# A change to a kernel

A Trainium2 kernel in raw Bass. Each change is traced through the code before it is run; then its result is given, and at the end why.

## The inputs

From the reference program:

~~~python
D_MODEL = 1024
BATCH = 1
SEQ = 256
DEPTH = 1
EPS = 1e-5
ROPE_THETA = 10000.0
GLA_HEADS = 4
GLA_DK = 64
GLA_DV = 128
GLA_GATE_RANK = 16
GLA_GATE_TEMP = 16.0
GLA_CHUNK = 64
GLA_QK = GLA_HEADS * GLA_DK
GLA_V = GLA_HEADS * GLA_DV
DIL_PAIRS = ((128, 1), (512, 4), (2048, 16))
DIL_GROUPS = 3
DIL_HEADS = 4
DIL_HEAD_DIM = 128
DIL_BLOCK = 128
DIL_W = DIL_GROUPS * DIL_HEADS * DIL_HEAD_DIM
DIL_OUT = DIL_HEADS * DIL_HEAD_DIM
N_BRANCHES = 2
MEM_LEN = 256
XATTN_HEADS = 4
XATTN_HEAD_DIM = 128
N_EXPERTS = 32
TOP_K = 4
D_FF = D_MODEL
SWIGLU_ALPHA = 1.702
SWIGLU_LIMIT = 7.0
MOE_BLOCK = 256
IN_SIZES = (GLA_QK, GLA_QK, GLA_V, GLA_V, GLA_GATE_RANK, DIL_W, DIL_W, DIL_W)
D_IN = 2 * GLA_QK + 2 * GLA_V + GLA_GATE_RANK + 3 * DIL_W
kernel_name = "hybrid_gla_dilated_moe_block"
~~~

The reference program's inputs, by name, type and shape:

~~~text
x: float32 [1, 256, 1024]
mem: float32 [1, 256, 1024]
positions: int32 [1, 256]
norm1_g: float32 [1, 1024]
w_in: float32 [1, 1024, 6160]
w_gla_a2: float32 [1, 16, 256]
b_gla_a2: float32 [1, 256]
gla_norm_g: float32 [1, 512]
w_branch_gla: float32 [1, 512, 1024]
w_branch_dil: float32 [1, 512, 1024]
w_branch_gate: float32 [1, 1024, 2048]
b_branch_gate: float32 [1, 2048]
w_mix_out: float32 [1, 1024, 1024]
norm2_g: float32 [1, 1024]
mem_norm_g: float32 [1, 1024]
w_xq: float32 [1, 1024, 512]
w_xkv: float32 [1, 1024, 1024]
w_xo: float32 [1, 512, 1024]
norm3_g: float32 [1, 1024]
w_router: float32 [1, 1024, 32]
b_router: float32 [1, 32]
w_gate: float32 [1, 32, 1024, 1024]
b_gate: float32 [1, 32, 1024]
w_up: float32 [1, 32, 1024, 1024]
b_up: float32 [1, 32, 1024]
w_down: float32 [1, 32, 1024, 1024]
b_down: float32 [1, 32, 1024]
final_norm_g: float32 [1024]
~~~

## The kernel

This version passes the check below. Parts that the changes do not touch are left out, as marked.

~~~python
from contextlib import ExitStack
import numpy as np
import concourse.bass as bass
from concourse import mybir
F32 = mybir.dt.float32
F16 = mybir.dt.float16
I32 = mybir.dt.int32
U32 = mybir.dt.uint32
ALU = mybir.AluOpType
ACT = mybir.ActivationFunctionType
AX = mybir.AxisListType.X
P = 128
T = 256
TT = T // P
D = 1024
C = D // P
M = 256
# ... lines 18 to 20 left out
DH = 128
NG = 3
NH = 4
SUB = 32
NSUB = P // SUB
E = 32
TOPK = 4
SLOTS = 64
EG = 4
GROUPS = E // EG
ROUNDS = T // SLOTS
LIMIT = 7.0
ALPHA = 1.702
NEG = -1.0e30
GLA_SCALE = DK ** -0.5
ATT_SCALE = DH ** -0.5
# ... lines 37 to 46 left out
HALVES += [f"mix{q}" for q in range(4)] + ["xv0", "xv1", "xq0", "xq1", "xo0", "xo1"]
HALF = UNIT
WS = 64.0
FILLS = ["vec"] + [f"x_T{i}" for i in range(4)] + ["q_g", "k_g", "alr", "v_g0", "v_g1", "r_g0", "r_g1", "lg"]
FILLS += [f"q_d{g}{a}" for g in range(NG) for a in range(2)] + ["bias", "cum"]
FILLS += [f"k_d{g}{a}" for g in range(NG) for a in range(2)]
for _h in range(GH):
    FILLS += [f"v_d{_h // 2}{_h % 2}", f"gs{_h}"]
FILLS += [f"m_T{i}" for i in range(4)] + ["v_d20", "v_d21", "go0", "go1"]
for _h in range(NH):
    FILLS += [f"s{_h}0", f"s{_h}1a", f"s{_h}1b", f"eg{2 * _h}", f"eg{2 * _h + 1}"]
    if _h == 0:
        FILLS += ["gt0", "gt1"]
    else:
        FILLS += [f"pt{_h - 1}{g}" for g in range(NG)]
    if _h == 2:
        FILLS += ["pv0"]
FILLS += ["xk0"] + [f"pt3{g}" for g in range(NG)] + ["pv1"]
# ... lines 65 to 71 stand in the diff
LAST_FILL = {k: k for k in HALVES if k in FILLS}
LAST_FILL.update({"gla0": "bg1", "dil0": "bd1", "gla1": "bg3", "dil1": "bd3", "xv1": "xv11", "xo0": "xo01", "xo1": "xo11"})
_N = FILLS.index("f_T0")
BANK = {f: i % BANKS if i < _N else (i - _N) % 4 for i, f in enumerate(FILLS)}
TURN = {f: sum(BANK[e] == BANK[f] for e in FILLS[:i]) for i, f in enumerate(FILLS)}
USES = [sum(BANK[f] == b for f in FILLS) for b in range(BANKS)]
def _program(nc, A, out):
    ctx = ExitStack()
    with ctx:
        def sb(name, shape, dt=F32):
            return ctx.enter_context(nc.sbuf_tensor(name, shape, dt))
        def sem(name):
            return ctx.enter_context(nc.semaphore(name))
# ... lines 85 to 88 left out
        reg_t = sb("reg_t", [P, C * T])
        reg_g = sb("reg_g", [P, 2 * C * T])
        reg_o = sb("reg_o", [P, 8 * T])
        reg_l = sb("reg_l", [P, 3072])
        ident = sb("ident", [P, P])
# ... lines 94 to 98 left out
        iota_s = sb("iota_s", [P, SLOTS])
        iota_e = sb("iota_e", [P, E])
        bT = sb("bT", [P, 2, C, E])
        g3 = sb("g3", [P, C])
        w_rt = sb("w_rt", [P, C, E])
        b_rt = sb("b_rt", [1, E])
        route = sb("route", [P, 3, TT, E])
        st = sb("st", [P, 64])
        ssq = sb("ssq", [P, 4, TT, 4])
        neg_half = sb("neg_half", [P, 4])
        over = sb("over", [P, 1], I32)
        place, gate, mask = route[:, 0], route[:, 1], route[:, 2]
        def region(r, at, *shape):
            n = int(np.prod(shape))
            v = r[:, at:at + n]
            if len(shape) == 1:
                return v
            names = "abcdef"[:len(shape)]
            return v.rearrange(f"p ({' '.join(names)}) -> p {' '.join(names)}",
                               **{k: s for k, s in zip(names[1:], shape[1:])})
# ... lines 119 to 122 left out
        vd = region(ring, at + 6144, TT, NG * NH * DH)
        brows = region(ring, at + 6144, 2, D)
        kS = region(ring, at + 9216, 2, TT, NSUB, P)
        S = region(ring, at + 11264, 2, 9 * P)
# ... lines 127 to 135 left out
        cut = [ring[:, (EARLY + i) * HALF:(EARLY + i + 1) * HALF].bitcast(F16)
               .rearrange("p (k n) -> p k n", k=2) for i in range(EARLY)]
        def parts(r, at, chunks):
            return r[:, at:at + chunks * T].bitcast(F16).rearrange("p (k c t) -> p k c t", k=2, c=chunks)
        def paired(u):
            return cut[u % EARLY].rearrange("p k (i c n) -> p k i c n", i=2, c=C)
        def rotary_cut(u, part, i):
            src = raw[u % EARLY].rearrange("p (c i n) -> p c i n", c=2 * C, i=2)
            dst = cut[u % EARLY].rearrange("p k (i c n) -> p k i c n", i=2, c=2 * C)
# ... lines 145 to 150 stand in the diff
        f = region(reg_m, 0, TT, C, P)
        out_sb = region(reg_m, 0, TT, D)
# ... lines 153 to 159 stand in the diff
        w_alr = region(reg_g, 2560, C, 16)
        w_alr16 = reg_g[:, 3968:4096].bitcast(F16).rearrange("p (k c n) -> p k c n", k=2, c=C)
# ... lines 162 to 169 stand in the diff
        g_sb = region(reg_g, 2048, C, SLOTS)
        sg_sb = region(reg_g, 2560, C, SLOTS)
        l_sb = region(reg_g, 3072, C, SLOTS)
        actT = region(reg_g, 3584, C, SLOTS)
        ogT = parts(reg_o, 0, 4)
        odT = parts(reg_o, 1024, 4)
        oxT = parts(reg_o, 0, 4)
        gateT = region(reg_o, 1024, T)
        qg = region(reg_l, 0, 2, T)
        kg = region(reg_l, 512, 2, T)
        vg = region(reg_l, 1024, TT, GH * P)
        qS = region(reg_l, 2048, 2, T)
        qX = region(reg_l, 2560, 2, P)
        kX = region(reg_l, 2816, 2, P)
        xq = region(reg_l, 0, NH, T)
        xk = region(reg_l, 1024, NH, M)
        xv = region(reg_l, 2048, TT, NH * DH)
        b_dn = region(reg_l, 0, D)
        gfin = region(reg_l, 1024, D)
        rows = region(reg_l, 0, P)
        pos_i = region(reg_l, 512, T).bitcast(I32)
        invf = region(reg_l, 768, 1)
        diff_i = region(reg_l, 1024, P).bitcast(I32)
        mod_i = region(reg_l, 1152, P).bitcast(I32)
        mod_f = region(reg_l, 1280, P)
        idx_u = region(reg_l, 2048, TT, 8).bitcast(U32)
        idx_f = region(reg_l, 2064, TT, TOPK)
# ... lines 197 to 208 stand in the diff
        gu_used, dn_used = sem("gu_used"), sem("dn_used")
        full = [sem(f"full{b}") for b in range(BANKS)]
        free = [sem(f"free{b}") for b in range(BANKS)]
        dve_chain, act_chain, pool_chain = sem("dve_chain"), sem("act_chain"), sem("pool_chain")
        norm_ss, norm_xn = sem("norm_ss"), sem("norm_xn")
        trig_in, trig_out = sem("trig_in"), sem("trig_out")
        mod_ready, masks_ready = sem("mod_ready"), sem("masks_ready")
        th_r, ln_ready, anchors, gla_exp, gla_qk, go_ss = (sem(n) for n in
            ("th_r", "ln_ready", "anchors", "gla_exp", "gla_qk", "go_ss"))
        s_ready, s_exp, s_prob, merged_sum, merged_ready = (sem(n) for n in
            ("s_ready", "s_exp", "s_prob", "merged_sum", "merged_ready"))
        xs_max, xs_exp, xs_prob = sem("xs_max"), sem("xs_exp"), sem("xs_prob")
        top_ready, top_exp, gate_ready, over_ready = (sem(n) for n in
            ("top_ready", "top_exp", "gate_ready", "over_ready"))
        sel_ready, selG_ready, gathered, xg_act, xg_dve, selT_full, selT_act, selT_dve = (sem(n) for n in
            ("sel_ready", "selG_ready", "gathered", "xg_act", "xg_dve", "selT_full", "selT_act", "selT_dve"))
        h_full, hs_act, hs_dve, T_full, g_ready, sg_ready, act_ready, y_full, y_ready, moe_chain = (sem(n) for n in
            ("h_full", "hs_act", "hs_dve", "T_full", "g_ready", "sg_ready", "act_ready", "y_full", "y_ready",
             "moe_chain"))
        root_asked, root_done = sem("root_asked"), sem("root_done")
        lin_chain, round_chain = sem("lin_chain"), sem("round_chain")
        acc_full, fin_ss, fin_ready, stored = sem("acc_full"), sem("fin_ss"), sem("fin_ready"), sem("stored")
        def take(eng, name):
            eng.wait_ge(full[BANK[name]], TURN[name] + 1)
            return pt[BANK[name]]
        def emptied(eng, name):
            eng.wait_ge(free[BANK[name]], TURN[name] + 1)
        def chain(eng, s):
            count = [0]
            def link(ins):
                count[0] += 1
                ins.then_inc(s, 1)
                eng.wait_ge(s, count[0])
# ... lines 242 to 254 left out
        for a in range(2):
# ... lines 256 to 262 left out
            SRC[f"xv{a}"] = w_xkv[:, :, 512 + a * 256:512 + (a + 1) * 256]
            for k, n in (("gla", 512), ("dil", 512), ("xo", 512), ("xq", 256)):
                SRC[f"{k}{a}"] = dense[k][:, :, a * n:(a + 1) * n]
        for q in range(4):
            SRC[f"mix{q}"] = dense["mix"][:, :, q * 256:(q + 1) * 256]
        for q in range(8):
            SRC[f"eg{q}"] = w_gate_br[:, :, q * 256:(q + 1) * 256]
# ... lines 270 to 278 stand in the diff
                with eng.Fori(1, ROUNDS) as r:
                    if eng.engine == nc.vector.engine:
                        next_round(eng, r)
                    with eng.Fori(0, GROUPS) as n:
                        body(n, r * GROUPS + n)
                eng.nop()
        @block.sync
        def _(sp):
# ... lines 287 to 331 left out
            def body(n, k):
# ... lines 333 to 337 left out
            sp.wait_ge(over_ready, 1)
# ... lines 339 to 351 left out
        def _(pool):
# ... lines 353 to 382 left out
            for i, k in enumerate(("b_gate", "b_up")):
                pool.dma_start(brows[0:E, i, :], A[k][0]).then_inc(ld_brows, 16)
# ... lines 385 to 387 left out
            pool.dma_start(g3[:], A["norm3_g"][0].rearrange("(p c) -> p c", c=C)).then_inc(ld_route, 16)
# ... lines 389 to 400 left out
            pool.dma_start(b_dn[0:E, :], A["b_down"][0]).then_inc(ld_late, 16)
# ... lines 402 to 408 left out
        def _(act):
# ... lines 410 to 414 left out
            def copy(dst, src):
                return act.activation(dst, src, ACT.Copy)
            def unscaled(dst, src):
                return act.activation(dst, src, ACT.Copy, scale=1 / WS)
            def free_bank(name):
                return free[BANK[name]]
            halves = [0]
            def cut_ahead(name, ahead=2):
                while halves[0] < min(HALVES.index(name) + ahead + 1, len(HALVES)):
                    u = halves[0]
                    halves[0] += 1
                    act.wait_ge(half_ld[u % EARLY], 16 * (u // EARLY + 1))
                    if u >= EARLY:
                        take(act, LAST_FILL[HALVES[u - EARLY]])
                    if HALVES[u][:3] in ("q_d", "k_d"):
                        for i in range(2):
                            dst, src = rotary_cut(u, 0, i)
                            ins = act.activation(dst, src, ACT.Copy, scale=WS)
                    else:
                        ins = act.activation(cut[u % EARLY][:, 0, :], raw[u % EARLY], ACT.Copy, scale=WS)
                    ins.then_inc(w_high, 1)
            def high(dst, src, scale):
                act.activation(dst, src, ACT.Copy, scale=scale).then_inc(x_high, 1)
# ... lines 438 to 441 left out
            def squares(norm, src, junk, t, part, n):
                act.activation(junk[:, t, part * n:(part + 1) * n], src[:, t, part * n:(part + 1) * n], ACT.Square,
                               accum_out=ssq[:, norm, t, part:part + 1]).then_inc(norm_ss, 1)
# ... lines 445 to 452 left out
            act.activation(w_alr16[:, 0], w_alr, ACT.Copy, scale=WS).then_inc(alr_cut, 1)
# ... lines 454 to 457 left out
            for name, dst in (("q_g", qg), ("k_g", kg)):
# ... lines 459 to 462 left out
                unscaled(dst.rearrange("p a b -> p (a b)"), b[:]).then_inc(free_bank(name), 1)
            b = take(act, "alr")
            act.wait_ge(consts, 9)
            act.activation(alr[0:16, :], b[0:16, 0:T], ACT.Copy, scale=1 / WS).then_inc(free_bank("alr"), 1)
# ... lines 467 to 470 left out
            for a in range(2):
                cut_ahead(f"v_g{a}")
                b = take(act, f"v_g{a}")
                unscaled(vg[:, :, a * 256:(a + 1) * 256], two_tiles(b)).then_inc(free_bank(f"v_g{a}"), 1)
# ... lines 475 to 487 left out
            copy(B.rearrange("p a b -> p (a b)"), b[:]).then_inc(free_bank("cum"), 1)
# ... lines 489 to 500 left out
            act.activation(qX, B[:, :, P:T], ACT.Exp).then_inc(gla_exp, 1)
# ... lines 502 to 506 left out
            for g in range(NG):
                for a in range(2):
# ... lines 509 to 511 left out
                    unscaled(vd[:, :, o:o + 256], two_tiles(b)).then_inc(free_bank(f"v_d{g}{a}"), 1)
# ... lines 513 to 526 left out
            def probs_T(hd):
                for g in range(2):
                    b = take(act, f"pt{hd}{g}")
                    copy(PT[:, hd % 2, g, :], b[:, 0:3 * P]).then_inc(free_bank(f"pt{hd}{g}"), 1)
            def branch_gates(q):
# ... lines 532 to 537 left out
                ins.then_inc(free_bank(f"eg{q}"), 1)
# ... lines 539 to 552 left out
            def x_keys(a):
                cut_ahead(f"xk{a}")
                b = take(act, f"xk{a}")
                unscaled(xk[:, 2 * a:2 * a + 2, :].rearrange("p a b -> p (a b)"), b[:])\
                    .then_inc(free_bank(f"xk{a}"), 1)
# ... lines 558 to 560 left out
            for q in range(4):
                if q % 2 == 0:
                    cut_ahead(f"dil{q // 2}")
# ... lines 564 to 567 left out
            for q in range(4):
                cut_ahead(f"mix{q}")
                emptied(act, f"mix{q}")
                for t in range(TT):
                    squares(2, h, xn, t, q, 256)
            cut_ahead("xv0")
            b = take(act, "xv0")
            unscaled(xv[:, :, 0:256], two_tiles(b)).then_inc(free_bank("xv0"), 1)
            for q in range(4):
                high_T("c_T", q, aT, vT[:, 16:24])
            cut_ahead("xv1")
            def x_values(t):
                b = take(act, f"xv1{t}")
                unscaled(xv[:, t, 256:512], b[:, 0:256]).then_inc(free_bank(f"xv1{t}"), 1)
            def x_queries(a):
# ... lines 583 to 628 stand in the diff
                    for i in range(2):
                        c = 2 * q + i
                        ins = act.activation(xg[:, c, :], pt[q][:, i * T:(i + 1) * T], ACT.Copy,
                                             scale=g3[:, c:c + 1])
                    ins.then_inc(xg_act, 1)
                for j in range(EG):
                    act.wait_ge(h_full, k * EG + (j + 1))
                    copy(hs[:, :, 0:64], pt[0][:].rearrange("p (q c) -> p c q", c=C)).then_inc(hs_act, 1)
                    if j == 0:
                        act.wait_ge(selT_full, 2 * k + 1)
                        copy(selT[:, 0:2].rearrange("p e t s -> p (e t s)"), pt[2][:]).then_inc(selT_act, 1)
                    for i in range(2):
                        act.wait_ge(g_ready, k * 2 * EG + (2 * j + i + 1))
                        act.activation(sg_sb[:, 4 * i:4 * i + 4, :], g_sb[:, 4 * i:4 * i + 4, :], ACT.Sigmoid,
                                       scale=ALPHA).then_inc(sg_ready, 1)
                    act.wait_ge(y_full, k * EG + (j + 1))
# ... lines 645 to 655 stand in the diff
            dve.wait_ge(round_chain, r + 1)
            dve.memset(st[:, 62:63], 0.0)
        @block.vector
        def _(dve):
            link = chain(dve, dve_chain)
# ... lines 661 to 665 left out
            def free_bank(name):
                return free[BANK[name]]
            squared, halves, highs = [0], [0], [0]
            def cut_ahead(name, ahead=2):
                while halves[0] < min(HALVES.index(name) + ahead + 1, len(HALVES)):
                    u = halves[0]
                    halves[0] += 1
                    dve.wait_ge(w_high, u + 1)
                    if HALVES[u][:3] in ("q_d", "k_d"):
                        for i in range(2):
                            dst, src = rotary_cut(u, 1, i)
                            ins = dve.scalar_tensor_tensor(dst, src, WS, rotary_cut(u, 0, i)[0],
                                                           ALU.mult, ALU.subtract)
                    else:
                        ins = dve.scalar_tensor_tensor(cut[u % EARLY][:, 1, :], raw[u % EARLY], WS,
                                                       cut[u % EARLY][:, 0, :], ALU.mult, ALU.subtract)
                    ins.then_inc(w_low, 1)
            def low(dst, src, scale, hi):
                highs[0] += 1
                dve.wait_ge(x_high, highs[0])
                return dve.scalar_tensor_tensor(dst, src, scale, hi, ALU.mult, ALU.subtract)
            def low_T(prefix, q, dst, gain):
# ... lines 688 to 693 left out
                ins.then_inc(free_bank(f"{prefix}{q}"), 1)
            def normed(norm, nparts, src, dst, at):
# ... lines 696 to 702 left out
                for t in range(TT):
                    dve.tensor_scalar(dst(t), src(t), st[:, at + t:at + t + 1], None, ALU.mult)\
                        .then_inc(norm_xn, 1)
# ... lines 706 to 709 left out
            dve.tensor_scalar(vT[:, 28:44], b[:, 28:44], 0.5, None, ALU.mult).then_inc(free_bank("vec"), 1)
# ... lines 711 to 746 left out
            for a in range(2):
# ... lines 748 to 751 left out
                dve.scalar_tensor_tensor(v, v, 1.0, b[:].rearrange("p (t n) -> p t n", t=TT), ALU.add, ALU.mult)\
                    .then_inc(free_bank(f"r_g{a}"), 1)
            b = take(dve, "lg")
            dve.wait_ge(ln_ready, 1)
            dve.scalar_tensor_tensor(la.rearrange("p a b -> p (a b)"), b[:], 0.0,
                                     lnz.rearrange("p a b -> p (a b)"), ALU.min, ALU.subtract)\
                .then_inc(free_bank("lg"), 1)
            def rotary(name, dst, before):
# ... lines 760 to 767 left out
                dve.tensor_tensor(dst[:, 1, :], rot[:, 0, 1, :], rot[:, 1, 0, :], ALU.add)\
                    .then_inc(free_bank(name), 1)
# ... lines 770 to 777 left out
            dve.tensor_copy(bT[:].rearrange("p a c e -> p (a c e)"), b[:]).then_inc(free_bank("bias"), 1)
# ... lines 779 to 802 left out
            for hd in range(GH):
# ... lines 804 to 807 left out
                dve.tensor_copy(scT[:, hd, 2 * P:3 * P], b[:, 2 * P:3 * P]).then_inc(free_bank(f"gs{hd}"), 1)
# ... lines 809 to 812 left out
            for t in range(TT):
# ... lines 814 to 820 left out
                ins.then_inc(free_bank(f"go{t}"), 1)
            maskf = masks[:].rearrange("p m s -> p (m s)")
            def scores(hd):
# ... lines 824 to 826 left out
                dve.tensor_tensor_reduce(out=S[:, i, 0:3 * P].rearrange("p (g s) -> p g s", g=NG),
                                         in0=b[:, 0:3 * P].rearrange("p (g s) -> p g s", g=NG),
                                         in1=masks[:, 1::2, :], scale=1.0, scalar=-3e38, op0=ALU.add, op1=ALU.max,
                                         accum_out=st[:, 32:33]).then_inc(free_bank(f"s{hd}0"), 1)
                b = take(dve, f"s{hd}1a")
                dve.tensor_tensor_reduce(out=S[:, i, 3 * P:7 * P], in0=b[:], in1=maskf[:, 0:4 * P], scale=1.0,
                                         scalar=-3e38, op0=ALU.add, op1=ALU.max, accum_out=st[:, 33:34])\
                    .then_inc(free_bank(f"s{hd}1a"), 1)
                b = take(dve, f"s{hd}1b")
                dve.tensor_tensor_reduce(out=S[:, i, 7 * P:9 * P], in0=b[:, 0:2 * P], in1=maskf[:, 4 * P:6 * P],
                                         scale=1.0, scalar=-3e38, op0=ALU.add, op1=ALU.max,
                                         accum_out=st[:, 34:35]).then_inc(free_bank(f"s{hd}1b"), 1)
# ... lines 839 to 849 left out
            def probs_T(hd):
                b = take(dve, f"pt{hd}2")
                dve.tensor_copy(PT[:, hd % 2, 2, :], b[:, 0:3 * P]).then_inc(free_bank(f"pt{hd}2"), 1)
            def out_low(name, dst, a):
                b = take(dve, name)
                low(dst[:, 1, 2 * a:2 * a + 2, :].rearrange("p a b -> p (a b)"), b[:], 1.0,
                    dst[:, 0, 2 * a:2 * a + 2, :].rearrange("p a b -> p (a b)")).then_inc(free_bank(name), 1)
# ... lines 857 to 871 left out
            for i in range(2):
                cut_ahead(f"gla{i}")
                for q in (2 * i, 2 * i + 1):
                    b = take(dve, f"bg{q}")
                    if q == 0:
                        emptied(dve, "eg7")
                    g0 = gates[:, 2 * q:2 * q + 2, :].rearrange("p a b -> p (a b)")
                    dve.scalar_tensor_tensor(g0, g0, 1.0, b[:], ALU.add, ALU.mult).then_inc(free_bank(f"bg{q}"), 1)
                cut_ahead(f"dil{i}")
                for q in (2 * i, 2 * i + 1):
# ... lines 882 to 884 left out
                    dve.scalar_tensor_tensor(g1, g1, 1.0, b[:], ALU.add, ALU.mult).then_inc(free_bank(f"bd{q}"), 1)
                    emptied(dve, f"bd{q}")
# ... lines 887 to 889 left out
            cut_ahead("xk1")
            for q in range(4):
                cut_ahead(f"mix{q}")
                b = take(dve, f"mix{q}")
                hh = h[:, :, q * 256:(q + 1) * 256]
                dve.scalar_tensor_tensor(hh, b[:].rearrange("p (t n) -> p t n", t=TT), 1 / WS, hh, ALU.mult, ALU.add)\
                    .then_inc(free_bank(f"mix{q}"), 1)
            normed(2, 4, lambda t: h[:, t, :], lambda t: xn[:, t, :], 4)
            cut_ahead("xv0")
            for q in range(4):
                low_T("c_T", q, aT, vT[:, 16:24])
            cut_ahead("xv1")
            def x_max(hd):
# ... lines 903 to 905 left out
                link(dve.reduce_max(m, b[:].rearrange("p (a b) -> p a b", a=2), AX))
                dve.tensor_scalar(st[:, 44 + 2 * i:46 + 2 * i], m, -ATT_SCALE, None, ALU.mult)\
                    .then_inc(xs_max, 1)
            def x_prob(hd):
                i = hd % 2
                dve.wait_ge(xs_exp, hd + 1)
# ... lines 912 to 923 stand in the diff
                    x_max(hd + 2)
# ... lines 925 to 931 stand in the diff
                    b = take(dve, f"xo{n}{t}")
                    hh = h[:, t, n * 512:(n + 1) * 512]
                    dve.scalar_tensor_tensor(hh, b[:], 1 / WS, hh, ALU.mult, ALU.add)\
# ... lines 935 to 944 stand in the diff
            for t in range(TT):
                ins = dve.max(top[:, t, :], logit[:, t, :])
            link(ins)
            for t in range(TT):
                ins = dve.max_index(idx_u[:, t, :], top[:, t, :], logit[:, t, :])
# ... lines 950 to 953 left out
            link(dve.tensor_tensor(hot, mid(iota_e[:], TT * TOPK), bc(idx_f.rearrange("p a b -> p (a b)"), E),
                                   ALU.is_equal))
            dve.reduce_sum(mask, hot.rearrange("p (t k) e -> p t e k", t=TT), AX).then_inc(gate_ready, 1)
            dve.wait_ge(top_exp, 2)
            link(dve.reciprocal(st[:, 54:56], st[:, 54:56]))
            link(dve.tensor_tensor(g4, g4, bc(st[:, 54:56], TOPK), ALU.mult))
            link(dve.tensor_tensor(hot_g, hot, bc(g4.rearrange("p a b -> p (a b)"), E), ALU.mult))
            dve.reduce_sum(gate, hot_g.rearrange("p (t k) e -> p t e k", t=TT), AX).then_inc(gate_ready, 1)
            b = take(dve, "pos")
            link(dve.scalar_tensor_tensor(place.rearrange("p a b -> p (a b)"), b[:, 0:TT * E], 1.0,
# ... lines 964 to 976 stand in the diff
                    count[0] += 1
# ... lines 978 to 987 stand in the diff
                        selG[:, t], s4.unsqueeze(2).to_broadcast([P, EG, 2, SLOTS]),
                        gate[:, t, bass.ds(n * EG, EG)].unsqueeze(2).unsqueeze(3).to_broadcast([P, EG, 2, SLOTS]),
                        ALU.mult)
                ins.then_inc(selG_ready, 1)
                for q in (1, 3):
                    dve.wait_ge(gathered, 4 * k + (q + 1))
                    dve.tensor_tensor(xg[:, 2 * q:2 * q + 2, :], pt[q][:].rearrange("p (a b) -> p a b", a=2),
                                      bc(g3[:, 2 * q:2 * q + 2], T), ALU.mult).then_inc(xg_dve, 1)
                for j in range(EG):
                    e = n * EG + j
                    dve.wait_ge(h_full, k * EG + (j + 1))
                    dve.tensor_copy(hs[:, :, 64:128], pt[1][:].rearrange("p (q c) -> p c q", c=C))\
                        .then_inc(hs_dve, 1)
                    if j == 0:
                        dve.wait_ge(selT_full, 2 * k + 2)
                        dve.tensor_copy(selT[:, 2:4].rearrange("p e t s -> p (e t s)"), pt[3][:])\
                            .then_inc(selT_dve, 1)
                    for i in range(2):
                        cc = slice(4 * i, 4 * i + 4)
                        up = pt[i][:].rearrange("p (c b s) -> p b c s", c=4, b=2)
                        bias = [bT[:, b, cc, bass.ds(e, 1)].to_broadcast([P, 4, SLOTS]) for b in range(2)]
                        dve.wait_ge(T_full, k * 2 * EG + (2 * j + i + 1))
                        link2(dve.tensor_tensor(g_sb[:, cc, :], up[:, 0], bias[0], ALU.add))
                        dve.tensor_scalar(g_sb[:, cc, :], g_sb[:, cc, :], LIMIT, None, ALU.min)\
                            .then_inc(g_ready, 1)
                        link2(dve.tensor_tensor(l_sb[:, cc, :], up[:, 1], bias[1], ALU.add))
                        link2(dve.tensor_scalar(l_sb[:, cc, :], l_sb[:, cc, :], LIMIT, -LIMIT, ALU.min, ALU.max))
                        dve.scalar_tensor_tensor(l_sb[:, cc, :], l_sb[:, cc, :], 1.0, g_sb[:, cc, :],
                                                 ALU.add, ALU.mult).then_inc(lin_chain, 1)
                        dve.wait_ge(lin_chain, k * 2 * EG + (2 * j + i + 1))
                        dve.wait_ge(sg_ready, k * 2 * EG + (2 * j + i + 1))
# ... lines 1019 to 1025 stand in the diff
                link(dve.tensor_tensor(v, v, st[:, 57 + 2 * t:58 + 2 * t], ALU.add))
                rsqrt_mean(v, v, D)
                if t == 0:
                    dve.wait_ge(ld_late, 16 * 2)
                for i in range(2):
                    dve.scalar_tensor_tensor(out_sb[:, t, i * 512:(i + 1) * 512], pt[4 + 2 * t + i][:], v,
# ... lines 1032 to 1034 left out
        def _(pe):
            mm = pe.matmul
            def fill(name):
                if TURN[name]:
                    pe.wait_ge(free[BANK[name]], TURN[name])
                return pt[BANK[name]]
# ... lines 1041 to 1047 left out
            def feature_major(name, w, rhs, nk, col=0, chunk_ready=None):
                b = fill(name)
                for i in range(2):
                    o = col + i * P
                    for c in range(nk):
                        if chunk_ready and i == 0:
                            chunk_ready(c)
                        for k, (pw, px) in enumerate(PASSES):
                            ins = mm(b[:, i * T:(i + 1) * T], w[:, pw, c, o:o + P], rhs[:, px, c, :],
                                     start=(c == 0 and k == 0), stop=(c == nk - 1 and k == 2))
                filled(ins, name)
            def pairs_ready(prefix):
                def ready(c):
                    if c % 2 == 0:
                        emptied(pe, f"{prefix}{c // 2}")
# ... lines 1063 to 1066 left out
            def token_major(name, w, lhs, nk, tiles, n, chunk_ready=None):
                b = fill(name)
                for i, t in enumerate(tiles):
                    for c in range(nk):
                        if chunk_ready and i == 0:
                            chunk_ready(c)
                        for k, (pw, px) in enumerate(PASSES):
                            ins = mm(b[:, i * n:(i + 1) * n], lhs[:, px, c, t * P:(t + 1) * P], w[:, pw, c, 0:n],
# ... lines 1075 to 1085 stand in the diff
            pe.wait_ge(ld_rows, 16 * 5)
            b = fill("vec")
            filled(pe.transpose(b[:, 0:44], rows[0:44, :], ident[0:44, 0:44]), "vec")
            norm_transposes("x_T", lambda t, c: xn[:, t, c * P:(c + 1) * P], 2)
            feature_major("q_g", weights("q_g"), aT, C, chunk_ready=pairs_ready("x_T"))
            feature_major("k_g", weights("k_g"), aT, C)
# ... lines 1092 to 1094 left out
            for c in range(C):
                for k, (pw, px) in enumerate(PASSES):
                    ins = mm(b[0:16, 0:T], w_alr16[:, pw, c, :], aT[:, px, c, :], start=(c == 0 and k == 0),
# ... lines 1098 to 1103 left out
            emptied(pe, "alr")
            for t in range(TT):
                ins = mm(b[:, t * T:(t + 1) * T], alr[0:17, t * P:(t + 1) * P], w2[0:17, :], start=True, stop=True)
            filled(ins, "lg")
            def rotary_halves(name):
# ... lines 1109 to 1111 left out
                for i in range(2):
                    for c in range(C):
                        for k, (pw, px) in enumerate(PASSES):
                            ins = mm(b[:, i * T:(i + 1) * T], w[:, pw, i, c, :], aT[:, px, c, :],
# ... lines 1116 to 1217 left out
            for q in range(4):
                emptied(pe, f"m_T{q}")
# ... lines 1220 to 1222 left out
            emptied(pe, "gt0")
            emptied(pe, "gt1")
            for i in range(2):
                for k, half, src in (("bg", "gla", ogT), ("bd", "dil", odT)):
                    if k == "bd" and i == 0:
                        emptied(pe, "pv0")
                        emptied(pe, "pv1")
# ... lines 1230 to 1239 left out
            token_major("xv10", w_xv1, memT, C, (0,), 256)
            feature_major("xq0", weights("xq0"), aT, C, chunk_ready=pairs_ready("c_T"))
            token_major("xv11", w_xv1, memT, C, (1,), 256)
            def x_scores(hd):
                emptied(pe, f"xq{hd // 2}")
                b = fill(f"xs{hd}")
                for t in range(TT):
                    ins = mm(b[:, t * M:(t + 1) * M], xq[:, hd, t * P:(t + 1) * P], xk[:, hd, :], start=True,
                             stop=True)
                filled(ins, f"xs{hd}")
            def x_transposes(hd):
                pe.wait_ge(xs_prob, hd + 1)
                b = fill(f"xt{hd}")
# ... lines 1253 to 1259 stand in the diff
                for i in range(2):
# ... lines 1261 to 1282 stand in the diff
                for t in range(TT):
                    token_major(f"xo{n}{t}", w, oxT, 4, (t,), 512, chunk_ready=None if n or t else pairs_ready("xpv"))
            acc = [[pt[4 + 2 * t + n] for n in range(2)] for t in range(TT)]
            for b in range(4, BANKS):
                pe.wait_ge(free[b], USES[b])
            for n in range(2):
                for t in range(TT):
                    emptied(pe, f"xo{n}{t}")
                    mm(acc[t][n][:], ident[:], h[:, t, n * 512:(n + 1) * 512], start=True, stop=False)
            norm_transposes("f_T", lambda t, c: f[:, t, c, :], 8)
            pe.wait_ge(ld_route, 48)
            b = fill("rt")
            mm(b[:, 0:TT * E], ones[0:1, :], mid(b_rt[:], TT), start=True, stop=False)
            for c in range(C):
                if c % 2 == 0:
                    emptied(pe, f"f_T{c // 2}")
                for t in range(TT):
                    ins = mm(b[:, t * E:(t + 1) * E], fT[:, c, t * P:(t + 1) * P], w_rt[:, c, :], start=False,
# ... lines 1301 to 1304 left out
            mm(b[:, 0:TT * E], tri_s[:], mask.rearrange("p a b -> p (a b)"), start=True, stop=False)
            filled(mm(b[:, E:2 * E], ones[:], mask[:, 0, :], start=False, stop=True), "pos")
            b = fill("all")
            mm(b[:, 0:E], ones[:], mask[:, 0, :], start=True, stop=False)
            filled(mm(b[:, 0:E], ones[:], mask[:, 1, :], start=False, stop=True), "all")
            pe.wait_ge(gate_ready, 2)
            b = fill("gT")
            for t in range(TT):
                ins = pe.transpose(b[0:E, t * P:(t + 1) * P], gate[:, t, :], ident[:])
# ... lines 1314 to 1327 stand in the diff
                    for q in range(2):
                        for i in range(2):
                            for t in range(TT):
                                o = (i * TT + t) * P
                                ins = pe.transpose(pt[2 + q][:, o:o + P],
                                                   selG[:, t, 2 * q + i].rearrange("p a s -> p (a s)"), ident[:])
# ... lines 1334 to 1337 left out
                for j in range(EG):
                    v = 12 * j
                    xe = [xg[:, c, j * SLOTS:(j + 1) * SLOTS] for c in range(C)]
                    for q in range(4):
# ... lines 1342 to 1345 left out
                        for i in range(2):
                            c = 2 * q + i
                            for nh in range(2):
                                for col, w in ((0, wg), (64, wu)):
                                    ins = mm(pt[nh][col:col + 64, :], xe[c], w[:, i, nh * 512:(nh + 1) * 512],
# ... lines 1351 to 1356 left out
                    pe.wait_ge(hs_act, k * EG + (j + 1))
                    pe.wait_ge(hs_dve, k * EG + (j + 1))
                    for i in range(2):
                        for c in range(4):
                            ins = pe.transpose(pt[i][:, c * P:(c + 1) * P], hs[:, 4 * i + c, :], ident[:])
# ... lines 1362 to 1365 left out
                    for q in range(4):
                        w = loaded(v + 8 + q)
                        if q % 2 == 0:
                            pe.wait_ge(act_ready, k * 2 * EG + (2 * j + q // 2 + 1))
# ... lines 1370 to 1377 left out
                    pe.wait_ge(y_ready, k * EG + (j + 1))
# ... lines 1379 to 1384 left out
            for t in range(TT):
                for n in range(2):
                    mm(acc[t][n][:], gateT[0:E, t * P:(t + 1) * P], b_dn[0:E, n * 512:(n + 1) * 512],
                       start=False, stop=True).then_inc(acc_full, 1)
# ... lines 1389 to 1407 left out
~~~

## The check

Each version is built for the chip and then run in the instruction-level simulator with its race detector on. The run must end, and the outputs must be finite and agree with the reference within bounds. A version can fail by a data race, a semaphore race, a deadlock, NaN or inf, wrong values, a read of memory that it has not written, or a refusal by the build. The simulator fills memory that was never written with NaN and refuses most reads of bytes that still belong to an earlier tile.

## Change 1, to the kernel above

~~~diff
--- before.py
+++ after.py
@@ -65,7 +65,7 @@
 for _i in range(2):
     FILLS += [f"bg{2 * _i}", f"bg{2 * _i + 1}", f"bd{2 * _i}", f"bd{2 * _i + 1}"]
 FILLS += ["xk1"] + [f"mix{q}" for q in range(4)] + ["xv0"] + [f"c_T{i}" for i in range(4)]
-FILLS += ["xv10", "xq0", "xv11", "xs0", "xs1", "xq1", "xt0", "xs2", "xt1", "xs3", "xpv0", "xt2", "xt3", "xpv1"]
+FILLS += ["xv10", "xq0", "xv11", "xq1", "xs0", "xs1", "xs2", "xs3", "xt0", "xt1", "xt2", "xpv0", "xt3", "xpv1"]
 FILLS += [f"xo{n}{t}" for n in range(2) for t in range(TT)]
 FILLS += [f"f_T{i}" for i in range(4)] + ["rt", "pos", "all", "gT"]
 assert len(set(FILLS)) == len(FILLS)
@@ -145,6 +145,7 @@
             return dst[:, part, i], src[:, :, i]
         aT = parts(reg_a, 0, C)
         fT = region(reg_a, 0, C, T)
+        f16 = h[:].rearrange("p t d -> p (t d)").bitcast(F16).rearrange("p (k t c n) -> p k t c n", k=2, t=TT, c=C)
         xg = region(reg_a, 0, C, T)
         memx = region(reg_m, 0, TT, D)
         mergedT = parts(reg_m, 0, C)
@@ -153,7 +154,7 @@
         memT = parts(reg_t, 0, C)
         hs = region(reg_t, 0, C, P)
         y = region(reg_t, 1024, 512)
-        sel = region(reg_t, 1536, TT, EG * SLOTS)
+        sel = reg_t[:, 1536:1536 + EG * SLOTS].bitcast(F16).rearrange("p (t n) -> p t n", t=TT)
         xn = region(reg_g, 0, TT, D)
         alr = region(reg_g, 2048, T)
         w2 = region(reg_g, 2304, T)
@@ -162,8 +163,8 @@
         trig = region(reg_g, 2688, 3, T)
         lnz = region(reg_g, 3456, TT, T)
         gates = region(reg_g, 0, 2 * C, T)
-        xP = region(reg_g, 2048, 2, TT, M)
-        xPT = region(reg_g, 3072, 2, 2, T)
+        xP = region(reg_g, 0, NH, TT, M)
+        xPT = region(reg_g, 2048, NH, 2, T)
         oneh = region(reg_g, 0, 2 * TT * TOPK, E)
         selG = region(reg_g, 0, TT, EG, 2, SLOTS)
         selT = region(reg_g, 1024, EG, TT, P)
@@ -197,12 +198,14 @@
         top = region(reg_l, 2080, TT, 8)
         g4 = region(reg_l, 2096, TT, TOPK)
         logit = region(reg_l, 2112, TT, E)
+        totals = region(reg_l, 2176, E)
         pt = [ctx.enter_context(nc.psum_tensor(f"bank{b}", [P, 512], F32)) for b in range(BANKS)]
         ld_x = [sem(f"ld_x{t}") for t in range(TT)]
         ld_mem, ld_rows, ld_small, ld_alr, ld_route, ld_late, ld_brows, consts = (sem(n) for n in
             ("ld_mem", "ld_rows", "ld_small", "ld_alr", "ld_route", "ld_late", "ld_brows", "consts"))
         half_ld = [sem(f"half_ld{s}") for s in range(EARLY)]
         w_high, w_low = sem("w_high"), sem("w_low")
+        f_high, f_low = sem("f_high"), sem("f_low")
         x_high = sem("x_high")
         alr_cut = sem("alr_cut")
         late_ld = [sem(f"late_ld{s}") for s in range(NSLOT)]
@@ -270,9 +273,11 @@
         def slot_of(v):
             return (v + 2 * EARLY) % NSLOT
         block = ctx.enter_context(nc.Block())
-        def expert_groups(eng, body):
+        def expert_groups(eng, body, decide=None):
             with eng.Fori(0, GROUPS) as n:
                 body(n, n)
+            if decide:
+                decide()
             eng.wait_ge(over_ready, 1)
             more = eng.value_load(over[0:1, 0:1], min_val=0, max_val=1)
             with eng.If(more > 0):
@@ -583,46 +588,56 @@
                 b = take(act, f"xq{a}")
                 unscaled(xq[:, 2 * a:2 * a + 2, :].rearrange("p a b -> p (a b)"), b[:])\
                     .then_inc(free_bank(f"xq{a}"), 1)
-                if a == 0:
-                    cut_ahead("xq0")
             x_values(0)
             x_queries(0)
             x_values(1)
+            cut_ahead("xq1")
+            x_queries(1)
             def x_exp(hd):
                 act.wait_ge(xs_max, hd + 1)
                 b = pt[BANK[f"xs{hd}"]]
                 for t in range(TT):
-                    act.activation(xP[:, hd % 2, t, :], b[:, t * M:(t + 1) * M], ACT.Exp, scale=ATT_SCALE,
+                    act.activation(xP[:, hd, t, :], b[:, t * M:(t + 1) * M], ACT.Exp, scale=ATT_SCALE,
                                    bias=st[:, 44 + 2 * (hd % 2) + t:45 + 2 * (hd % 2) + t],
                                    accum_out=st[:, 48 + 2 * (hd % 2) + t:49 + 2 * (hd % 2) + t])\
                         .then_inc(xs_exp if t == 0 else free_bank(f"xs{hd}"), 1)
             def x_probs_T(hd):
                 b = take(act, f"xt{hd}")
-                copy(xPT[:, hd % 2].rearrange("p a b -> p (a b)"), b[:]).then_inc(free_bank(f"xt{hd}"), 1)
+                copy(xPT[:, hd].rearrange("p a b -> p (a b)"), b[:]).then_inc(free_bank(f"xt{hd}"), 1)
             def x_out_T(a):
                 b = take(act, f"xpv{a}")
                 high(oxT[:, 0, 2 * a:2 * a + 2, :].rearrange("p a b -> p (a b)"), b[:], 1.0)
             x_exp(0)
             x_exp(1)
-            x_queries(1)
             x_probs_T(0)
             x_exp(2)
             x_probs_T(1)
             x_exp(3)
+            x_probs_T(2)
             x_out_T(0)
-            x_probs_T(2)
             x_probs_T(3)
-            cut_ahead("xq1")
             x_out_T(1)
             for n in range(2):
                 for t in range(TT):
                     emptied(act, f"xo{n}{t}")
                     squares(3, h, xn, t, n, 512)
             act.wait_ge(ld_route, 48)
+            for q in (0, 2):
+                b = take(act, f"f_T{q}")
+                for i in range(2):
+                    c = 2 * q + i
+                    ins = act.activation(fT[:, c, :], b[:, i * T:(i + 1) * T], ACT.Copy, scale=g3[:, c:c + 1])
+                ins.then_inc(free_bank(f"f_T{q}"), 1)
+            for t in range(TT):
+                copy(f16[:, 0, t], f[:, t]).then_inc(f_high, 1)
             act.wait_ge(top_ready, 1)
             for t in range(TT):
                 act.activation(g4[:, t, :], top[:, t, 0:TOPK], ACT.Exp, bias=st[:, 52 + t:53 + t],
                                accum_out=st[:, 54 + t:55 + t]).then_inc(top_exp, 1)
+            b = take(act, "all")
+            copy(totals, b[:, 0:E]).then_inc(free_bank("all"), 1)
+            b = take(act, "gT")
+            copy(gateT[0:E, :], b[0:E, 0:T]).then_inc(free_bank("gT"), 1)
             def body(n, k):
                 for q in (0, 2):
                     act.wait_ge(gathered, 4 * k + (q + 1))
@@ -645,11 +660,11 @@
                     copy(y, pt[2][:]).then_inc(y_ready, 1)
             expert_groups(act, body)
             for t in range(TT):
-                act.wait_ge(acc_full, 2 * t + 2)
                 for i in range(2):
+                    act.wait_ge(acc_full, 2 * t + i + 1)
                     act.activation(out_sb[:, t, i * 512:(i + 1) * 512], pt[4 + 2 * t + i][:], ACT.Square,
                                    accum_out=st[:, 56 + 2 * t + i:57 + 2 * t + i]).then_inc(fin_ss, 1)
-        LINKS = 2 + 3 * 2 * EG
+        LINKS = 3 * 2 * EG
         def next_round(dve, r):
             dve.wait_ge(round_chain, r)
             dve.tensor_scalar(place, place, -float(SLOTS), None, ALU.add).then_inc(round_chain, 1)
@@ -912,12 +927,12 @@
                 emptied(dve, f"xs{hd}")
                 link(dve.reciprocal(st[:, 48 + 2 * i:50 + 2 * i], st[:, 48 + 2 * i:50 + 2 * i]))
                 for t in range(TT):
-                    ins = dve.tensor_scalar(xP[:, i, t, :], xP[:, i, t, :], st[:, 48 + 2 * i + t:49 + 2 * i + t],
+                    ins = dve.tensor_scalar(xP[:, hd, t, :], xP[:, hd, t, :], st[:, 48 + 2 * i + t:49 + 2 * i + t],
                                             None, ALU.mult)
                 ins.then_inc(xs_prob, 1)
+            cut_ahead("xq1")
             x_max(0)
             x_max(1)
-            cut_ahead("xq0")
             for hd in range(NH):
                 x_prob(hd)
                 if hd + 2 < NH:
@@ -925,7 +940,6 @@
                 if hd == 2:
                     out_low("xpv0", oxT, 0)
             out_low("xpv1", oxT, 1)
-            cut_ahead("xq1")
             for n in range(2):
                 cut_ahead(f"xo{n}")
                 for t in range(TT):
@@ -935,10 +949,13 @@
                         .then_inc(free_bank(f"xo{n}{t}"), 1)
             normed(3, 2, lambda t: h[:, t, :].rearrange("p (q c) -> p c q", c=C), lambda t: f[:, t], 6)
             dve.wait_ge(ld_route, 48)
-            for q in range(4):
+            for q in (1, 3):
                 b = take(dve, f"f_T{q}")
                 dve.tensor_tensor(fT[:, 2 * q:2 * q + 2, :], b[:].rearrange("p (a b) -> p a b", a=2),
                                   bc(g3[:, 2 * q:2 * q + 2], T), ALU.mult).then_inc(free_bank(f"f_T{q}"), 1)
+            for t in range(TT):
+                dve.wait_ge(f_high, t + 1)
+                dve.tensor_tensor(f16[:, 1, t], f[:, t], f16[:, 0, t], ALU.subtract).then_inc(f_low, 1)
             b = take(dve, "rt")
             dve.tensor_copy(logit.rearrange("p a b -> p (a b)"), b[:, 0:TT * E]).then_inc(free_bank("rt"), 1)
             emptied(dve, "rt")
@@ -964,13 +981,11 @@
                                           mask.rearrange("p a b -> p (a b)"), ALU.add, ALU.mult))
             link(dve.tensor_scalar(place, place, -1.0, None, ALU.add))
             dve.memset(st[:, 61:62], 0.0).then_inc(free_bank("pos"), 1)
-            b = take(dve, "all")
-            dve.reduce_max(st[:, 60:61], b[:, 0:E], AX).then_inc(free_bank("all"), 1)
-            b = take(dve, "gT")
-            dve.tensor_copy(gateT[0:E, :], b[0:E, 0:T]).then_inc(free_bank("gT"), 1)
             dve.memset(st[:, 63:64], 0.0).then_inc(round_chain, 1)
-            emptied(dve, "all")
-            dve.tensor_scalar(over[:], st[:, 60:61], float(SLOTS), None, ALU.is_gt).then_inc(over_ready, 1)
+            def overflow():
+                emptied(dve, "all")
+                link(dve.reduce_max(st[:, 60:61], totals, AX))
+                dve.tensor_scalar(over[:], st[:, 60:61], float(SLOTS), None, ALU.is_gt).then_inc(over_ready, 1)
             def body(n, k):
                 count = [0]
                 def link2(ins):
@@ -978,10 +993,11 @@
                     ins.then_inc(moe_chain, 1)
                     dve.wait_ge(moe_chain, k * LINKS + count[0])
                 for t in range(TT):
-                    link2(dve.tensor_tensor(sel[:, t, :].rearrange("p (e s) -> p e s", e=EG),
+                    ins = dve.tensor_tensor(sel[:, t, :].rearrange("p (e s) -> p e s", e=EG),
                                             bc(place[:, t, bass.ds(n * EG, EG)], SLOTS), mid(iota_s[:], EG),
-                                            ALU.is_equal))
-                dve.memset(st[:, 62:63], 0.0).then_inc(sel_ready, 1)
+                                            ALU.is_equal)
+                ins.then_inc(sel_ready, 1)
+                dve.wait_ge(sel_ready, k + 1)
                 for t in range(TT):
                     s4 = sel[:, t, :].rearrange("p (e s) -> p e s", e=EG)
                     ins = dve.tensor_tensor(
@@ -1019,7 +1035,7 @@
                         dve.tensor_tensor(actT[:, cc, :], l_sb[:, cc, :], sg_sb[:, cc, :], ALU.mult)\
                             .then_inc(act_ready, 1)
                 assert count[0] == LINKS, count[0]
-            expert_groups(dve, body)
+            expert_groups(dve, body, overflow)
             for t in range(TT):
                 dve.wait_ge(fin_ss, 2 * t + 2)
                 v = st[:, 56 + 2 * t:57 + 2 * t]
@@ -1075,11 +1091,12 @@
                                      start=(c == 0 and k == 0), stop=(c == nk - 1 and k == 2))
                 filled(ins, name)
             def norm_transposes(prefix, src, count):
-                pe.wait_ge(norm_xn, count)
                 for q in range(4):
                     b = fill(f"{prefix}{q}")
-                    for i in range(2):
-                        for t in range(TT):
+                    for t in range(TT):
+                        if q == 0:
+                            pe.wait_ge(norm_xn, count - TT + t + 1)
+                        for i in range(2):
                             ins = pe.transpose(b[:, i * T + t * P:i * T + (t + 1) * P], src(t, 2 * q + i), ident[:])
                     filled(ins, f"{prefix}{q}")
             pe.wait_ge(consts, 1)
@@ -1253,7 +1270,7 @@
                 for s in range(2):
                     for t in range(TT):
                         ins = pe.transpose(b[:, s * T + t * P:s * T + (t + 1) * P],
-                                           xP[:, hd % 2, t, s * P:(s + 1) * P], ident[:])
+                                           xP[:, hd, t, s * P:(s + 1) * P], ident[:])
                 filled(ins, f"xt{hd}")
             def x_out(a):
                 b = fill(f"xpv{a}")
@@ -1261,22 +1278,20 @@
                     hd = 2 * a + i
                     emptied(pe, f"xt{hd}")
                     for s in range(2):
-                        ins = mm(b[:, i * T:(i + 1) * T], xv[:, s, hd * P:(hd + 1) * P], xPT[:, i, s, :],
+                        ins = mm(b[:, i * T:(i + 1) * T], xv[:, s, hd * P:(hd + 1) * P], xPT[:, hd, s, :],
                                  start=(s == 0), stop=(s == 1))
                 filled(ins, f"xpv{a}")
             for name in ("xk0", "xk1", "xv0", "xv10"):
                 emptied(pe, name)
-            x_scores(0)
-            x_scores(1)
             feature_major("xq1", weights("xq1"), aT, C)
+            for hd in range(NH):
+                x_scores(hd)
             x_transposes(0)
+            x_transposes(1)
+            x_transposes(2)
+            x_out(0)
+            x_transposes(3)
             emptied(pe, "xv11")
-            x_scores(2)
-            x_transposes(1)
-            x_scores(3)
-            x_out(0)
-            x_transposes(2)
-            x_transposes(3)
             x_out(1)
             for n in range(2):
                 w = weights(f"xo{n}")
@@ -1314,14 +1329,16 @@
             filled(ins, "gT")
             for b in range(4):
                 pe.wait_ge(free[b], USES[b])
+            pe.wait_ge(f_low, TT)
             per = 12 * EG
             def body(n, k):
                 pe.wait_ge(sel_ready, k + 1)
                 for q in range(4):
                     for i in range(2):
                         for t in range(TT):
-                            ins = mm(pt[q][:, i * T:(i + 1) * T], f[:, t, 2 * q + i, :], sel[:, t, :],
-                                     start=(t == 0), stop=(t == TT - 1))
+                            for part in range(2):
+                                ins = mm(pt[q][:, i * T:(i + 1) * T], f16[:, part, t, 2 * q + i, :], sel[:, t, :],
+                                         start=(t == 0 and part == 0), stop=(t == TT - 1 and part == 1))
                     ins.then_inc(gathered, 1)
                 def scatter_matrices():
                     pe.wait_ge(selG_ready, k + 1)
~~~

### Trace

1. Hunks in order.
- FILLS: `xq1` moves before `xs0`, all four `xs` run together, then `xt0 xt1 xt2 xpv0 xt3 xpv1`. Same 14 names.
- `f16`: a fp16 view over `h`. `sel` becomes fp16 at reg_t 1536..1791.
- `xP` moves to reg_g 0..2047 and `xPT` to 2048..4095, both per head. `totals` is new at reg_l 2176..2207. `f_high` and `f_low` are new semaphores.
- `expert_groups` gains `decide`.
- ACT: `cut_ahead("xq1")` and `x_queries(1)` move up; head indices change; `f_T0/2` and `all`/`gT` are drained here; the high half of f is made here; the `acc_full` waits are finer. `LINKS` drops by 2.
- DVE: `cut_ahead("xq1")` moves before `x_max(0)`; `f_T1/3` and the low half stay here; `overflow` is deferred; the `sel` links are gone.
- PE: `norm_transposes` waits per t; the attention order changes; the gather uses two fp16 parts.

2. Fill order against PE. PE issues xv10, xq0, xv11, xq1, xs0..xs3, xt0, xt1, xt2, x_out(0), xt3, x_out(1), which is the FILLS order. The upper four of the eight banks are named by `for b in range(4, BANKS)` and `pt[4 + 2 * t + n]`. Numbering xv10 as 0: xq1=3, xs0..xs3=4..7, xt0..xt2=8..10 (after xv10, xq0, xv11), xpv0=11 (after xq1), xt3=12 (after xs0), xpv1=13 (after xs1), xo00=14 (after xs2). The list length is unchanged, so the `xo` and `f_T` banks do not move.

3. Can the attention phase deadlock? ACT: queries 0 and 1, exp0, exp1, T0, exp2, T1, exp3, T2, out0, T3, out1. DVE: max0, max1, prob0, max2, prob1, max3, prob2, low(xpv0), prob3, low(xpv1). xs2 needs `emptied(pe, "xq1")`, which ACT gives before exp0. exp2 needs xs_max=3, given after prob0, which needs only exp0. exp3 needs xs_max=4, after prob1. xt2 needs xs_prob=3, after exp2. x_out(0) needs xt0 and xt1 emptied. DVE blocks in `out_low("xpv0", ...)` until x_out(0), which PE now issues before xt3. Then prob3 gives xs_prob=4, xt3 and T3 follow. If xt3 stood before x_out(0), a cycle would exist; it does not.

4. Weight cuts. `cut_ahead("xv1")` already cuts through xq1, since index+3 covers xv1, xq0, xq1. `cut_ahead("xq1")` adds xo0 and xo1. EARLY is in a left-out line; the lookahead keeps three halves in use, and with 3 ACT takes xv11 and then xq0, with 4 it takes fills at or before xv11. PE fills all of them before xq1, so ACT does not wait on itself. DVE waits `w_high` for xo0 and xo1, which ACT raises before x_exp(0), without needing xs_max. SP's raw loads stand in left-out lines; the low cuts they would plausibly need come from earlier calls.

5. Does xP at reg_g 0 overwrite live `xn`? The c_T transposes read xn. x_exp(0) waits `xs_max`, which follows xs0, filled by PE after c_T. The Trainium skill (TensorE) states that matmuls start and complete in program order. DVE finished `gates` (0..4095) before mix0 was filled. Later `squares(3, h, xn, ...)` writes 0..2047 after `emptied(act, "xo00")`; PE filled xo00 after every xt. xP is 4·2·256=2048 elements and xPT the same, so reg_g ends at 4096 exactly.

6. Per-head statistics still alternate by hd%2. x_max(2) overwrites st 44..45 after x_prob(0) executed `emptied(dve, "xs0")`, which comes from exp0's second activation. st 48..49 are next written by exp2, after xs_max=3, raised behind prob0 in the DVE queue. x_out(0) reads xv columns 0..255, covered by `emptied` of xv0; columns 256..511 are guarded by `emptied(pe, "xv11")` before x_out(1).

7. Is `h` dead when f16 is written? 2·2·8·128=4096 fp16 elements equal h's 2048 fp32. Readers: ACT squares, DVE `normed(3...)`, PE `mm(acc[t][n][:], ident[:], h...)`. ACT writes after `take(act, "f_T2")`; PE filled it after the acc matmuls and after norm_xn 8, which follows DVE's reads and the squares. DVE's low writes follow `f_high`. The final output uses acc banks, so h has no later printed reader. `f` itself is overwritten only by out_sb, after acc_full.

8. `norm_transposes`: for f_T the waits are 7 and then 8, for x_T 1 and then 2. `normed` increments in t order on one engine. All later q run after the second wait. Transposes accumulate nothing, so the interleaving leaves values intact.

9. Routing tail. PE `rt` needs f_T0/f_T2 emptied (ACT) and f_T1/f_T3 (DVE). DVE waits f_high before `take(dve, "rt")`; ACT raises f_high without waiting for DVE beyond f. ACT gives top_exp before `take(act, "all")`; `all` needs mask, `gT` needs gate_ready 2. No cycle. Each of the banks 0..3 still gets one free per fill, so `free[b] >= USES[b]` is met, and it covers gateT's write. totals lies past logit (2112..2175); its old tenant xv was last read by x_out(1), long before.

10. Removed DVE `take(dve, "gT")`: it also proved that gate was written. Is gate now read unordered by the selG multiply? After `reduce_sum(gate, ...)` come two `link` calls on place, with waits on the completion of later DVE instructions. The Trainium skill (PSUM) calls the VectorE queue strict FIFO, so the wait on the later op covers gate; each body also waits `sel_ready`. Closed. place itself is linked.

11. `sel`: two writes, the second raises sel_ready, and DVE waits k+1 before its own read. PE waits k+1 too. Next body's sel writes follow T_full for this k, hence after PE's gather. Links per body: 3·2·4=24=`LINKS`, so the assert and k·LINKS hold. Across rounds round_chain goes 1, 2 as before.

12. `overflow`: over is written after the eight DVE bodies and before DVE's own `wait_ge(over_ready, 1)`. ACT and PE wait for it only after their bodies. SP has its own `sp.wait_ge(over_ready, 1)` after left-out lines; if first-round loads stood behind it there would be a stall, but its body definition and lines 333 to 337 precede the wait. Nothing printed shows a cycle. totals and st 60 survive the groups: no body write touches them.

13. Gather arithmetic: both operands are fp16, sel is exactly 0 or 1, and high plus low keeps about 22 bits of a normalised f. Start only at t=0, part=0; four matmuls accumulate in fp32. The second i group's start clears bits of a finished group. PE waits `f_low` = 2 first. sel is 512 fp16 elements in 256 words. Mixed dtypes into DVE match the `cut` low pass, and DVE computes in fp32.

14. Tail: acc_full counts t-major then n, so 2t+i+1 matches bank 4+2t+i. PE may write the neighbour bank meanwhile, which is a different bank and does not collide.

15. Weighing: no printed line yields a fault. The riskiest new access is f16 over h, closed by `take(act, "f_T2")` behind the identity matmuls. The residual doubt is SP's unseen lines around its `over_ready` wait. The forecast is a pass.

Verdict before the run: it passes the check (chance of passing: 87 in 100).

### Result

The version passed the check.

## Why change 1 passed

A near version failed with a data race:

~~~text
RaceCondition: Single-core race (core 0)
WRITE(reg_g) without proper synchronization with prior op READ(reg_g) which is PE instruction #2488, but this WRITE is only synchronized with PE instructions through #2487.
Prior Instruction I-5394 :  PE Matmult wait:S[free2]>=14 out=[dt.float32@bank5_set:[[512, 128], [1, 256]]] in=[dt.float32@reg_g_set+3072:[[4096, 128], [1, 256]], dt.float32@reg_l_set+2048:[[3072, 128], [1, 128]]] start_tensor_calc=True stop_tensor_calc=False tile_size=(128, 128) tile_position=(0, 0) 
[cut]
~~~

From that version to this one:

~~~diff
--- before.py
+++ after.py
@@ -164,6 +164,6 @@
         lnz = region(reg_g, 3456, TT, T)
         gates = region(reg_g, 0, 2 * C, T)
-        xP = region(reg_g, 1024, NH, TT, M)
-        xPT = region(reg_g, 3072, 2, 2, T)
+        xP = region(reg_g, 0, NH, TT, M)
+        xPT = region(reg_g, 2048, NH, 2, T)
         oneh = region(reg_g, 0, 2 * TT * TOPK, E)
         selG = region(reg_g, 0, TT, EG, 2, SLOTS)
@@ -604,5 +604,5 @@
             def x_probs_T(hd):
                 b = take(act, f"xt{hd}")
-                copy(xPT[:, hd % 2].rearrange("p a b -> p (a b)"), b[:]).then_inc(free_bank(f"xt{hd}"), 1)
+                copy(xPT[:, hd].rearrange("p a b -> p (a b)"), b[:]).then_inc(free_bank(f"xt{hd}"), 1)
             def x_out_T(a):
                 b = take(act, f"xpv{a}")
@@ -1279,5 +1279,5 @@
                     emptied(pe, f"xt{hd}")
                     for s in range(2):
-                        ins = mm(b[:, i * T:(i + 1) * T], xv[:, s, hd * P:(hd + 1) * P], xPT[:, i, s, :],
+                        ins = mm(b[:, i * T:(i + 1) * T], xv[:, s, hd * P:(hd + 1) * P], xPT[:, hd, s, :],
                                  start=(s == 0), stop=(s == 1))
                 filled(ins, f"xpv{a}")
~~~

The easiest break is the buffer that ACT fills from the transposes. ACT now runs `x_probs_T(2)` before `x_out_T(0)`, and PE fills xt2 just before `x_out(0)`. ACT's `take` on xt2 therefore proves only that the transposes are done, not that `x_out(0)` has read heads 0 and 1. What keeps this right is `xPT = region(reg_g, 2048, NH, 2, T)` with `copy(xPT[:, hd]...)`: head 2 starts at 3072, while heads 0 and 1 occupy 2048..3071.

The near version had two slots from 3072 and `xPT[:, hd % 2]`, so head 2 overwrote head 0's slot. The message fits. PE #2488 reads `reg_g_set+3072` with `reg_l_set+2048` (xv, head 0) into bank5, with start True and stop False: the first matmul of `x_out(0)`. The unnamed WRITE is likely the copy for head 2. It is ordered only through #2487, likely the last xt2 transpose.

The rule comes from the message: a write must be ordered after the prior read, and a semaphore raised by an earlier PE instruction does not cover a later one. Four slots remove the shared bytes. xP takes 0..2047, xPT 2048..4095, and reg_g holds 4096.

On a chip. No chip run of this version is shown, and a pass in the simulator leaves that open.

The trace in hindsight. The forecast was right, but its reasons leave the main risk unasked. Step 5 comes nearest: it counts xP and xPT at 2048 elements each and dates their old tenants. It never asks whether `x_probs_T(2)` can overwrite what `x_out(0)` still reads. Step 3 lists T2 before out0 and xt2 before x_out(0), tests them only for deadlock, and so passes the race by. The closing step names f16 as riskiest; the near run points to xPT. Step 11 stops its count short: `ROUNDS` is 4, so `round_chain` goes on from 2 to 4. Step 4 rested on the unprinted value of EARLY and on unseen raw loads, and step 12 on unseen SP lines; the pass settles both doubts for the simulator.

To carry over. When a reorder lets one engine refill a rotating buffer earlier, check that the semaphore it waits on is raised after the last read of that slot, not merely after the transpose that supplies the new data; otherwise order the write after that read, or give each head its own slot.
